# A change to a kernel

A Trainium2 kernel in raw Bass. Each change is traced through the code before it is run; then its result is given, and at the end why.

## The inputs

From the reference program:

~~~python
D_MODEL = 1024
BATCH = 1
SEQ = 256
DEPTH = 2
GRID_W = 64
CTX_LEN = 256
NORM_EPS = 1e-6
ROPE_THETA = 10000.0
Q_BLOCK = 128
GDN_HEADS = 8
GDN_DK = 64
GDN_DV = 64
GDN_CONV = 5
GDN_CHUNK = 64
GDN_QK_W = GDN_HEADS * GDN_DK
GDN_V_W = GDN_HEADS * GDN_DV
MLA_HEADS = 8
MLA_NOPE = 64
MLA_ROPE = 32
MLA_V = 64
MLA_Q_LORA = 256
MLA_KV_LORA = 128
NA_HEADS = 8
NA_DIM = 64
NA_WIN_H = 8
NA_WIN_W = 16
NA_W = NA_HEADS * NA_DIM
GQA_HEADS = 8
GQA_KV_HEADS = 2
GQA_DIM = 64
D_FF = -(-(8 * D_MODEL) // (3 * 256)) * 256
EVEN_SPLITS = (2 * GDN_QK_W + GDN_V_W, GDN_V_W, 2 * GDN_HEADS, 2 * GDN_HEADS, MLA_Q_LORA, MLA_KV_LORA, MLA_ROPE)
ODD_SPLITS = (NA_W, NA_W, NA_W, GQA_HEADS * GQA_DIM, GQA_KV_HEADS * GQA_DIM, GQA_KV_HEADS * GQA_DIM)
IN_EVEN = sum(EVEN_SPLITS)
IN_ODD = sum(ODD_SPLITS)
MIX_EVEN = GDN_V_W + MLA_HEADS * MLA_V
MIX_ODD = NA_W + GQA_HEADS * GQA_DIM
N_EVEN = (DEPTH + 1) // 2
N_ODD = DEPTH // 2
HEAD_DIM = 64
ATTN_WIDTH = D_MODEL // 2
KV_HEADS = 2
def setup_inputs(seed=0):
    out = dict(first_inputs(seed))
    for name, value in second_inputs(seed + 1).items():
        if name != "x":
            out[name + "_2"] = value
    return out
def setup_inputs(seed=0):
    import zlib
    import numpy as np
    out = dict(_drawn_inputs(seed))
    spreads = {}
    factors = {'mla_q_norm': 4.703,
     'mla_kv_norm': 2.98,
     'na_rpb': 12.351,
     'gqa_q_norm': 4.458,
     'gqa_k_norm': 4.477,
     'conv_ln_b_2': 4.665,
     'gdn_out_norm': 2.921}
    for name, (base, spread) in spreads.items():
        noise = np.random.default_rng([zlib.crc32(name.encode()), seed]).standard_normal(out[name].shape)
        drawn = base * np.exp(spread * noise) if base else spread * noise
        out[name] = jnp.asarray(drawn.astype(out[name].dtype))
    for name, factor in factors.items():
        out[name] = (out[name] * factor).astype(out[name].dtype)
    return out
~~~

## The kernel

This version passes the check below. Parts that the changes do not touch are left out, as marked.

~~~python
from contextlib import ExitStack
from dataclasses import dataclass
import concourse.bass as bass
from concourse import mybir
import numpy as np
F32 = mybir.dt.float32
I32 = mybir.dt.int32
ALU = mybir.AluOpType
ACT = mybir.ActivationFunctionType
AX = mybir.AxisListType.X
P = 128
D = 1024
KT = D // P
S = 256
# ... lines 15 to 38 left out
def pack_tiles(w, tiles, rows=None):
# ... lines 40 to 181 left out
    at, out = 0, {}
# ... lines 183 to 212 left out
        self.sem, self.n = sem, 0
    def reserve(self, k):
        b = self.n
        self.n += k
        return b
def need(eng, deps):
    for sig, count in deps:
        if count > 0:
            eng.wait_ge(sig.sem, count)
class Plan:
    ENGINES = ("sync", "gpsimd", "scalar", "vector", "tensor")
    def __init__(self, nc, ctx, const_at, vector_at, n_blocks):
# ... lines 225 to 232 left out
        self.psum = ctx.enter_context(nc.psum_tensor("banks", [P, 8, 512], F32))
# ... lines 234 to 238 left out
    def sbuf(self, name, n, dt=F32):
        return self.ctx.enter_context(self.nc.sbuf_tensor(name, [P, n], dt))[:, :]
    def counter(self, name):
        if name not in self.counters:
            self.counters[name] = Counter(self.ctx.enter_context(self.nc.semaphore(name)))
        return self.counters[name]
    def c(self, name):
        at, n = self.const_at[name]
        return self.const[:, at:at + n]
    def v(self, name):
        at, n = self.vector_at[name]
        return self.vec[:, at:at + n]
    def bank(self, n, width=512):
        return self.psum[:, n, 0:width]
# ... lines 253 to 269 left out
    def in_turn(self, eng, name):
        sig = self.steps[name]
        def step(ins):
            sig.n += 1
            ins.then_inc(sig.sem, 1)
            eng.wait_ge(sig.sem, sig.n)
            return ins
        return step
def matmul_stage(K, n_m, n_k, rhs, T, evac, deps, who=None, k_ready=None, rows=None, banks=(0, 1, 2, 3), squares=False):
    who = who or (lambda m: "scalar")
    made, out = K.counter("products"), {e: K.counter(f"taken_out_by_{e}") for e in ("scalar", "vector")}
    b = made.reserve(n_m)
    after = []
# ... lines 283 to 290 left out
    def sum_squares(dve):
        for m in range(1, n_m):
# ... lines 293 to 295 left out
            dve.tensor_tensor(out=K.sums[:, 0:T], in0=K.sums[:, 0:T], in1=K.square[:, m % 2, 0:T], op=ALU.add).then_inc(added.sem, 1)
    def square(act, m, ps):
        if m >= 3:
            act.wait_ge(added.sem, sb + m - 2)
        return act.activation(K.square[:, m % 2, 0:T] if m else K.sums[:, 0:T], ps, ACT.Square)
    def tensor(pe):
        need(pe, deps)
        for m in range(n_m):
# ... lines 304 to 306 left out
            for k in range(n_k):
# ... lines 308 to 310 left out
                mm = pe.matmul(K.psum[lo:hi, banks[m % nb], 0:T], K.block(first[m] + k)[:, lo:hi], rhs(k), start=(k == 0), stop=(k == n_k - 1))
            mm.then_inc(made.sem, 1)
    def taker(mine):
        def program(eng):
            for m in range(n_m):
                if who(m) == mine:
                    lo, hi = rows(m) if rows else (0, P)
                    eng.wait_ge(made.sem, b + m + 1)
                    ins = evac(eng, m, K.psum[lo:hi, banks[m % nb], 0:T])
                    if squares:
                        ins = square(eng, m, K.psum[lo:hi, banks[m % nb], 0:T])
# ... lines 322 to 325 left out
    K.add(tensor=tensor, scalar=taker("scalar"), vector=sum_squares if squares else taker("vector"))
# ... lines 327 to 331 left out
    return list(last.values())
def token_stage(K, n_k, width, lhs, n_t, evac, deps, banks=(0, 1, 2, 3)):
    made, out = K.counter("products"), K.counter("taken_out_by_scalar")
    b, e = made.reserve(1), out.reserve(n_t)
    n = -(-width // P)
    first = K.next_blocks(n_k * n, (made, b + 1))
    def tensor(pe):
        need(pe, deps)
        for k in range(n_k):
            K.arrived(pe, first + k * n)
            for t in range(n_t):
                mm = pe.matmul(K.bank(banks[t], width), lhs(k, t), K.block(first + k * n, n)[:, 0:width], start=(k == 0), stop=(k == n_k - 1))
        mm.then_inc(made.sem, 1)
    def scalar(act):
        act.wait_ge(made.sem, b + 1)
        for t in range(n_t):
# ... lines 348 to 397 stand in the diff
    nt = T // P
    total, root, inverse = K.psum[:, 4, 0:nt], K.token_root[:, 0:nt], K.token_inverse[:, 0:nt]
    def scalar(act):
        act.wait_ge(summed.sem, su + 1)
        act.activation(root, total, ACT.Sqrt, bias=K.c("eps"), scale=1.0 / D).then_inc(rooted.sem, 1)
    def tensor(pe):
        need(pe, deps)
        for t in range(nt):
            mm = pe.matmul(total[:, t:t + 1], sums[:, t * P:t * P + P], K.c("ones")[:, 0:1], start=True, stop=True)
        mm.then_inc(summed.sem, 1)
        pe.wait_ge(inverted.sem, iv + 1)
        for t in range(nt):
            mm = pe.matmul(K.bank(5)[:, t * P:t * P + P], inverse[:, t:t + 1].to_broadcast([P, P]), K.c("ident"), start=True, stop=True)
        mm.then_inc(spread.sem, 1)
    def vector(dve):
        dve.wait_ge(rooted.sem, ro + 1)
        dve.reciprocal(inverse, root).then_inc(inverted.sem, 1)
        dve.wait_ge(spread.sem, sp + 1)
        apply(dve, 0, K.bank(5, T), lambda ins: ins.then_inc(applied.sem, 1))
    K.add(scalar=scalar, tensor=tensor, vector=vector)
    return applied, ap, [(applied, ap + KT)]
def root_table(K):
    K.add(scalar=lambda act: act.activation(K.spare, K.c("eps"), ACT.Sqrt))
def modulated_norm(K, h, T, lo, gain, shift, out, deps, src_ready=None, beside=None):
# ... lines 422 to 434 stand in the diff
        return (lambda k: [(applied, ap + k + 1)]), ready
    def scalar(act):
        for k in range(KT):
            act.wait_ge(applied.sem, ap + k + 1)
            for hf in halves:
                o = hf * S - lo
                ins = act.activation(out[:, k, o:o + S], out[:, k, o:o + S], ACT.Identity, bias=shift(k, hf))
            ins.then_inc(shifted.sem, 1)
    K.add(scalar=scalar)
    return (lambda k: [(shifted, b + k + 1)]), [(shifted, b + KT)]
def residual(K, h, T, lo, y, gain, deps):
    halves = range(lo // S, 2)
    def apply(dve, g, r, emit):
        marks = K.steps["vector"]
        for k in range(KT + 1):
            if k < KT:
                for hf in halves:
                    o = hf * S - lo
                    ins = dve.scalar_tensor_tensor(out=y[:, k, o:o + S], in0=y[:, k, o:o + S], scalar=gain(k, hf), in1=r[:, o:o + S], op0=ALU.mult, op1=ALU.mult)
                ins.then_inc(marks.sem, 1)
                marks.n += 1
            if k:
                dve.wait_ge(marks.sem, marks.n - (k < KT))
                emit(dve.tensor_tensor(out=h[:, k - 1, lo:lo + T], in0=h[:, k - 1, lo:lo + T], in1=y[:, k - 1, 0:T], op=ALU.add))
    applied, ap, ready = token_norm(K, K.sums[:, 0:T], T, apply, deps)
    return ready, lambda k: [(applied, ap + k + 1)]
class Modulation:
    def __init__(self, K, layer, n, silu, mod, product_bank, turned_bank, row=None, split=None, first_bank=None):
        self.K, self.layer, self.n, self.silu, self.mod = K, layer, n, silu, mod
        self.banks, self.split, self.first_bank = (product_bank, turned_bank), split or KT, first_bank
        self.sig = [K.counter(x) for x in ("mod_product", "mod_kept", "mod_turned", "mod_added")]
        self.at = [x.reserve(m) for x, m in zip(self.sig, (KT, 2 if split else 1, 1, 1))]
# ... lines 467 to 469 left out
        self.row = K.root[:, self.at[1] % 2, :] if row is None else row
    def reserve(self, lo, hi):
        for k in range(lo, hi):
            self.first.append(self.K.next_blocks(16, (self.sig[0], self.at[0] + k + 1)))
# ... lines 474 to 480 left out
    def keep_second(self, dve):
        need(dve, self.after(0))
        need(dve, self.first_kept())
        dve.tensor_tensor(out=self.row, in0=self.row, in1=self.K.bank(self.banks[0]), op=ALU.add).then_inc(self.sig[1].sem, 1)
    def product(self, pe, lo=0, hi=KT):
        if lo == 0:
            need(pe, self.K.silu_ready)
        for k in range(lo, hi):
            for j in range(4):
                self.K.arrived(pe, self.first[k] + 4 * j)
                o = self.K.psum[32 * j:32 * j + 32, self.first_bank if k < self.split < KT else self.banks[0], :]
                mm = pe.matmul(o, self.silu[:, k, :], self.K.block(self.first[k] + 4 * j, 4), start=(k in (0, self.split)), stop=(k in (self.split - 1, KT - 1)))
            mm.then_inc(self.sig[0].sem, 1)
    def keep(self, act):
# ... lines 495 to 497 left out
        act.activation(self.row, self.K.bank(self.banks[0]), ACT.Copy).then_inc(self.sig[1].sem, 1)
# ... lines 499 to 503 left out
    def add(self, dve):
        need(dve, self.after(2))
        bias = self.K.v("b_mod").rearrange("p (l n j m) -> p l n j m", l=2, n=3, j=4)[:, self.layer, self.n]
        two = self.K.bank(self.banks[1]).rearrange("p (m j c x) -> p j m c x", m=4, j=4, c=2)[:, :, :, :, 0]
        out = self.mod[:, self.layer, 16 * self.n:16 * self.n + 16, :].rearrange("p (j m) c -> p j m c", j=4)
        dve.tensor_tensor(out=out, in0=two, in1=bc(bias, 3, 2), op=ALU.add).then_inc(self.sig[3].sem, 1)
def first_norm(K, h, piece, gains, gain, shift, out, tokens_ready, rest_of_constants):
    counts = {"squared": KT, "summed": 1, "rooted": 1, "row_inverses": 1, "n_unit": KT, "n_gains": 1, "n_by_scalar": KT // 2, "n_by_vector": KT // 2}
    sg = {n: K.counter(n) for n in counts}
    at = {n: sg[n].reserve(c) for n, c in counts.items()}
    r = K.inverse[:, 0, :]
    halves = lambda k: [(out[:, k, hf * S:hf * S + S], gain(k, hf), shift(k, hf)) for hf in range(2)]
    def tensor(pe):
        piece.product(pe, 0, 3)
        for k in range(KT):
            pe.wait_ge(sg["squared"].sem, at["squared"] + k + 1)
            mm = pe.matmul(K.bank(5), K.c("ones"), out[:, k, :], start=(k == 0), stop=(k == KT - 1))
        mm.then_inc(sg["summed"].sem, 1)
        piece.product(pe, 3, KT)
        piece.turn(pe)
    def scalar(act):
        need(act, tokens_ready)
        for k in range(KT):
            act.activation(out[:, k, :], h[:, k, :], ACT.Square).then_inc(sg["squared"].sem, 1)
        act.wait_ge(sg["summed"].sem, at["summed"] + 1)
        act.activation(r, K.bank(5), ACT.Sqrt, bias=K.c("eps"), scale=1.0 / D).then_inc(sg["rooted"].sem, 1)
# ... lines 530 to 537 left out
    def vector(dve):
        dve.wait_ge(sg["rooted"].sem, at["rooted"] + 1)
        dve.reciprocal(r, r).then_inc(sg["row_inverses"].sem, 1)
        dve.wait_ge(sg["row_inverses"].sem, at["row_inverses"] + 1)
# ... lines 542 to 545 left out
        gains(dve, K.in_turn(dve, "vector")).then_inc(sg["n_gains"].sem, 1)
# ... lines 547 to 552 left out
    K.add(tensor=tensor, scalar=scalar, vector=vector)
    return lambda k: [(sg[("n_by_vector", "n_by_scalar")[k % 2]], at[("n_by_vector", "n_by_scalar")[k % 2]] + k // 2 + 1)]
def gain_stage(K, deps, todo):
    sig = K.counter("gains")
    b = sig.reserve(1)
    def vector(dve):
        need(dve, deps)
        todo(dve, K.in_turn(dve, "vector")).then_inc(sig.sem, 1)
    K.add(vector=vector)
# ... lines 562 to 570 left out
def attention_stage(K, rounds, outs, deps, buf, beside=None):
# ... lines 572 to 574 left out
    sg = {x: K.counter(x) for x in names}
    at = {x: sg[x].reserve(c) for x, c in names.items()}
# ... lines 577 to 580 left out
    maximum, total, inverse = small[:, 0:4], small[:, 4:8], small[:, 8:12]
# ... lines 582 to 590 left out
        ins = eng.tensor_copy(o, ps) if by[i] else eng.activation(o, ps, ACT.Copy)
        ins.then_inc(kept[by[i]].sem, 1)
    def tensor(pe):
# ... lines 594 to 617 left out
        def spread_inverse(r):
            pe.wait_ge(sg["row_inverses"].sem, at["row_inverses"] + r + 1)
# ... lines 620 to 624 left out
            mm.then_inc(sg["spread_inverses"].sem, 1)
# ... lines 626 to 644 left out
    def scalar(act):
        def exponent(i):
# ... lines 647 to 650 left out
            act.activation(prob[:, i % 4, 0:x.n], K.bank(i % 4, x.n), ACT.Exp, bias=maximum[:, i % 4:i % 4 + 1],
                           accum_out=total[:, i % 4:i % 4 + 1]).then_inc(sg["probabilities"].sem, 1)
        for r in range(len(rounds) + 1):
# ... lines 654 to 658 left out
            if r and r % 4 == 0:
                g = r // 4
                act.wait_ge(sg["spread_inverses"].sem, at["spread_inverses"] + r)
# ... lines 662 to 664 left out
    def vector(dve):
        for r in range(len(rounds) + 2):
# ... lines 667 to 672 left out
            if r < len(rounds):
                dve.wait_ge(sg["probabilities"].sem, at["probabilities"] + 2 * r + 2)
                if r >= 2:
                    dve.wait_ge(sg["spread_inverses"].sem, at["spread_inverses"] + r - 1)
                s = 2 * r % 4
                dve.reciprocal(inverse[:, s:s + 2], total[:, s:s + 2]).then_inc(sg["row_inverses"].sem, 1)
# ... lines 679 to 687 left out
    K.add(tensor=tensor, scalar=scalar, vector=vector)
    return [(sg["group_out"], at["group_out"] + len(outs))]
def rope_stage(K, items, rot, T, deps, tmp):
# ... lines 691 to 693 left out
    def tensor(pe):
        need(pe, deps)
        for i, (x, lo, hi, *_) in enumerate(items):
            if i >= 2:
                pe.wait_ge(done.sem, e + i - 1)
            pe.matmul(K.psum[lo:hi, 4 + i % 2, 0:T], rot[lo:hi, lo:hi], x, start=True, stop=True).then_inc(turned.sem, 1)
    def vector(dve):
        step = K.in_turn(dve, "vector")
        need(dve, deps)
        for i, (x, lo, hi, cos, sin, out) in enumerate(items):
# ... lines 704 to 710 left out
    K.add(tensor=tensor, vector=vector)
    return [(done, e + n)]
class TokenProjection:
# ... lines 714 to 716 left out
    def __init__(self, K, x, n_k, token_sums, weight_sums, y, k_ready, groups, ahead=1, half=1, turned=(5, 6, 7, 3), junk=None, sets_free=(), banks=None, behind=None):
        self.K, self.n, self.k_ready, self.groups = K, n_k // 2, k_ready, groups
# ... lines 719 to 722 left out
        self.bank = {i: K.bank(b) for i, b in (banks or self.BANK).items()}
        n = self.n
        counts = {"f_weights": n, "f_tokens": len(groups), "f_products": n + 5, "f_first": 1, "f_quarters": 4}
        self.sg = {c: K.counter(c) for c in counts}
        self.at = {c: self.sg[c].reserve(x) for c, x in counts.items()}
# ... lines 728 to 733 left out
    def reserve_tail(self):
        counts = {"squared": 4, "summed": 1, "rooted": 2, "row_inverses": 2, "taken_out_by_vector": 3, "taken_out_by_scalar": 1, "turned": KT, "applied": KT}
# ... lines 736 to 744 left out
        K, sg = self.K, self.sg
# ... lines 746 to 751 left out
        step = K.in_turn(dve, name)
# ... lines 753 to 755 left out
        step(dve.tensor_tensor(out=t1, in0=b12, in1=b11, op=ALU.subtract))
        step(dve.tensor_tensor(out=t2, in0=b22, in1=t1, op=ALU.subtract))
        dve.tensor_tensor(out=t4, in0=b21, in1=t2, op=ALU.subtract).then_inc(sg["f_weights"].sem, 1)
    def add_tokens(self, dve, g, name="vector"):
        lo, hi = self.groups[g]
        need(dve, self.k_ready(2 * hi - 1))
        step = self.K.in_turn(dve, name)
        a11, a12, a21, a22 = (a[:, lo:hi] for a in (self.a11, self.a12, self.a21, self.a22))
        s1, s2, s4 = self.s[g]
        step(dve.tensor_tensor(out=s1, in0=a21, in1=a22, op=ALU.add))
        step(dve.tensor_tensor(out=a21, in0=a11, in1=a21, op=ALU.subtract))
        step(dve.tensor_tensor(out=s2, in0=s1, in1=a11, op=ALU.subtract))
# ... lines 768 to 771 left out
        K, n = self.K, self.n
# ... lines 773 to 786 left out
        return pe.matmul(self.bank[i], left, b, start=(p == 0), stop=(p == n - 1))
    def pairs(self, pe, lo, hi, banks_free=None):
# ... lines 789 to 813 left out
                mm = pe.transpose(self.tile(k)[:, half * P:half * P + P], self.y[:, 2 * half + k // 4, k % 4 * P:k % 4 * P + P], self.K.c("ident"))
# ... lines 815 to 823 left out
    def roots(self, act):
        sg, y = self.sg, self.y
        sums, partial, root = self.K.token_sum, self.K.token_partial, self.K.token_root[:, 0:2]
        for j, q in enumerate((0, 3, 2, 1)):
# ... lines 828 to 830 left out
            act.activation(self.junk[:, j % 2], y[:, q], ACT.Square, accum_out=sums[:, q:q + 1]).then_inc(sg["squared"].sem, 1)
            if j >= 2:
# ... lines 833 to 835 left out
                act.activation(root[:, half:half + 1], sums[:, q:q + 1], ACT.Sqrt, bias=partial[:, half:half + 1], scale=1.0 / D).then_inc(sg["rooted"].sem, 1)
    def scale_second(self, act):
        sg, y, inverse = self.sg, self.y, self.K.token_inverse[:, 0:2]
        need(act, [self.hit("row_inverses", 2)])
        act.activation(y[:, 1], y[:, 1], ACT.Copy, scale=inverse[:, 0:1]).then_inc(sg["taken_out_by_scalar"].sem, 1)
    def combine(self, dve):
        sg, y, bank = self.sg, self.y, self.bank
        sums, partial = self.K.token_sum, self.K.token_partial
        step = self.K.in_turn(dve, "vector")
# ... lines 845 to 857 left out
        dve.tensor_scalar(partial, sums[:, 0:4:3], 1.0 / D, EPS, ALU.mult, ALU.add).then_inc(sg["summed"].sem, 1)
        need(dve, [self.final(3)])
        add(1, 1, 3).then_inc(sg["f_quarters"].sem, 1)
    def scale(self, dve):
        sg, y = self.sg, self.y
        root, inverse = self.K.token_root[:, 0:2], self.K.token_inverse[:, 0:2]
        for half in (1, 0):
            iv = inverse[:, half:half + 1]
            need(dve, [self.hit("rooted", 2 - half)])
            dve.reciprocal(iv, root[:, half:half + 1]).then_inc(sg["row_inverses"].sem, 1)
# ... lines 868 to 870 left out
    def residual(self, dve, h, gain, tiles):
        lo = self.half * S
        for k in tiles:
            need(dve, [self.hit("turned", k // 2 * 2 + 2)])
            x = h[:, k, lo:lo + S]
            dve.scalar_tensor_tensor(out=x, in0=self.tile(k), scalar=gain(k, self.half), in1=x, op0=ALU.mult, op1=ALU.add).then_inc(self.sg["applied"].sem, 1)
# ... lines 877 to 888 left out
        K = self.K
        K.add(tensor=tensor, scalar=self.norm, vector=vector)
# ... lines 891 to 897 left out
        self.K, self.u, self.gk, self.gv = K, u, gk, gv
        self.made = K.counter("products")
        self.at = self.made.reserve(2)
# ... lines 901 to 932 left out
        K = self.K
# ... lines 934 to 938 left out
        K.add(tensor=lambda pe: self.keys(pe, S, K.bank(7)).then_inc(made.sem, 1), scalar=scalar)
        return [(out, o + 1)]
    def late_values(self, banks_free):
        K = self.K
# ... lines 943 to 953 left out
        K.add(tensor=tensor, scalar=scalar)
        return [(out, o + 1)]
class WideOut:
    def __init__(self, K, R, mix, piece):
        self.K, self.piece, self.u = K, piece, R.u.rearrange("p (k n) -> p k n", k=KT)
        area = Area(R.arena[:, 0:14848])
        weight_sums = [[area.get(512) for _ in range(4)] for _ in range(2)]
        groups = [(0, 2), (2, 4)]
        first, second = (by_group([area.get(4, P) for _ in range(3)], groups) for _ in range(2))
        banks = {1: 0, 2: 1, 3: 2, 4: 4, 5: 5, 6: 6, 7: 7}
# ... lines 964 to 971 left out
    def shift(self, act, tiles):
        for k in tiles:
            need(act, [(self.unit, self.unit_at + k + 1)])
            act.activation(self.u[:, k, 0:S], self.u[:, k, 0:S], ACT.Identity, bias=self.next_shift(k, 0)).then_inc(self.shifted.sem, 1)
    def run(self, h, gain, next_gain, next_shift, attention_done):
        K, a, b, u, piece = self.K, self.a, self.b, self.u, self.piece
        a.reserve_tail()
        counts = {"squared": KT, "summed": 1, "rooted": 1, "n_unit": KT, "shifted": KT}
        sg = {c: K.counter(c) for c in counts}
        at = {c: sg[c].reserve(x) for c, x in counts.items()}
# ... lines 982 to 984 left out
        root, inverse = K.root[:, 0, 0:S], K.inverse[:, 0, 0:S]
        def tensor(pe):
# ... lines 987 to 1021 left out
            def sums(pe):
# ... lines 1023 to 1025 left out
                mm.then_inc(sg["summed"].sem, 1)
# ... lines 1027 to 1031 left out
        def scalar(act):
# ... lines 1033 to 1037 left out
            for k in range(KT):
                act.activation(self.squares[:, k], h[:, k, 0:S], ACT.Square).then_inc(sg["squared"].sem, 1)
            b.take_first(act)
            need(act, [hit("summed", 1)])
            act.activation(root, K.bank(3, S), ACT.Sqrt, bias=K.c("eps"), scale=1.0 / D).then_inc(sg["rooted"].sem, 1)
# ... lines 1043 to 1078 left out
        K.add(tensor=tensor, scalar=scalar, vector=vector)
        return (lambda k: [hit("shifted", k + 1)]), *b.done()
class WideDown:
    GROUPS = [(0, 4), (4, 8), (8, 11)]
    def __init__(self, K, R, wide, hidden, n_k, weight_sums, quarters):
        self.K, self.wide, self.u = K, wide, R.u.rearrange("p (k n) -> p k n", k=KT)
# ... lines 1085 to 1092 left out
        ready = lambda k: wide.ready(k)
# ... lines 1094 to 1100 left out
    def run(self, h, gain, next_gain, next_shift, banks_free, keys):
        K, a, b, u, n = self.K, self.a, self.b, self.u, self.a.n
        a.reserve_tail()
        counts = {"squared": KT, "summed": 1, "rooted": 1, "applied": KT, "shifted": KT}
        sg = {c: K.counter(c) for c in counts}
        at = {c: sg[c].reserve(x) for c, x in counts.items()}
        b.reserve_tail()
        hit = lambda name, i: (sg[name], at[name] + i)
        root, inverse = K.root[:, 0, 0:S], K.inverse[:, 0, 0:S]
        banks = {1: [a.hit("f_first", 1)], 2: [a.hit("f_quarters", 1)], 3: [a.hit("f_quarters", 4)]}
# ... lines 1111 to 1122 left out
            mm.then_inc(sg["summed"].sem, 1)
# ... lines 1124 to 1132 left out
                act.activation(self.squares[:, k], h[:, k, 0:S], ACT.Square).then_inc(sg["squared"].sem, 1)
            need(act, [hit("summed", 1)])
            act.activation(root, K.bank(3, S), ACT.Sqrt, bias=K.c("eps"), scale=1.0 / D).then_inc(sg["rooted"].sem, 1)
# ... lines 1136 to 1159 left out
                dve.scalar_tensor_tensor(out=u[:, k, 0:S], in0=h[:, k, 0:S], scalar=next_gain(k, 0), in1=inverse, op0=ALU.mult, op1=ALU.mult).then_inc(sg["applied"].sem, 1)
# ... lines 1161 to 1165 left out
        K.add(tensor=tensor, scalar=scalar, vector=vector)
        return (lambda k: [hit("shifted", k + 1)]), *b.done()
def feed_forward(K, u, T, n_f, hidden, tmp, deps, k_ready, parts):
# ... lines 1169 to 1190 left out
    groups = [(lo, min(lo + 4, n_f // 2)) for lo in range(0, n_f // 2, 4)]
    sums, weight_sums, y = parts
# ... lines 1193 to 1203 left out
    K.add(tensor=tensor, scalar=scalar, vector=vector)
    return down, [(mixed, h + n_f)]
class WideFeedForward:
    H = KT // 2
    def __init__(self, K, u, n_f, hidden, token_sums, sums, quarters, first_out):
        self.K, self.u, self.n = K, u, n_f
        self.hidden, self.t, self.s, self.z, self.p1 = hidden, token_sums, sums, quarters, first_out
        counts = {"f_weights": n_f, "f_tokens": 4, "f_products": n_f, "f_first": n_f, "f_quarters": n_f, "f_gate": n_f // 2, "f_hidden": n_f // 2}
        self.sg = {c: K.counter(c) for c in counts}
        self.at = {c: self.sg[c].reserve(x) for c, x in counts.items()}
# ... lines 1214 to 1223 left out
        K, sg, at = self.K, self.sg, self.at
# ... lines 1225 to 1228 left out
        step = K.in_turn(dve, "vector")
# ... lines 1230 to 1232 left out
        step(dve.tensor_tensor(out=s1, in0=a21, in1=a22, op=ALU.add))
        step(dve.tensor_tensor(out=s2, in0=s1, in1=a11, op=ALU.subtract))
# ... lines 1235 to 1240 left out
        K, sg, at, H, u, n = self.K, self.sg, self.at, self.H, self.u, self.n
# ... lines 1242 to 1326 left out
        K.add(tensor=tensor, scalar=scalar, vector=vector)
# ... lines 1328 to 1350 left out
    sg = {n: K.counter(n) for n in per}
    at = {n: sg[n].reserve(c * NP) for n, c in per.items()}
# ... lines 1353 to 1587 left out
        step = K.in_turn(dve, "vector")
        need(dve, deps)
        ident = bc(K.c("ident64"), 1, 8)
# ... lines 1591 to 1668 left out
    K.add(tensor=tensor, scalar=scalar, vector=vector, gpsimd=gpsimd)
    return [(sg[n], at[n] + per[n] * NP) for n in ("g_o_out", "g_uw_out")] + fills[-1].after(3)
def even_projections(K, R, u, k_ready, qkvT, gate, qd, kvd, kpe, ktok, vtok, pads, conv, narrow, low_squares):
    G = R.gate
# ... lines 1673 to 1675 left out
    NF = 19
    counts = {"e_gates": 1, "e_product": NF, "e_taken": NF, "e_cleared": 1, "e_conv": 12, "e_silu": 12, "e_square": 8, "e_sum": 8, "e_root": 8,
              "e_unit": 8, "e_turned": 8, "e_turn_out": 8, "e_narrow": 1, "e_spread": 1, "e_key": 1, "e_shifted": 1, "e_soft": 1, "e_decay": 1,
              "e_cumsum": 1, "e_diff": 1, "e_factors": 1, "e_last": 1, "e_rows": 1, "e_small": 2, "e_low_square": 2, "e_low_sum": 2, "e_low_root": 2, "e_low": 2}
    sg = {n: K.counter(n) for n in counts}
    at = {n: sg[n].reserve(c) for n, c in counts.items()}
# ... lines 1682 to 1913 left out
    ready = [(sg[n], at[n] + counts[n]) for n in ("e_last", "e_factors", "e_key", "e_unit", "e_turn_out")]
    return ready, [(sg["e_low"], at["e_low"] + 2)], last
def output_norm(K, O, gate, deps):
    squared, summed, rooted, done = (K.counter(n) for n in ("o_square", "o_sum", "o_root", "o_gated"))
    sq, su, ro = (c.reserve(4) for c in (squared, summed, rooted))
# ... lines 1919 to 1943 left out
def even_mixer(K, R, u, k_ready, mod_pieces):
    T = T2
# ... lines 1946 to 1951 left out
    G = R.gate
    ya = Area(R.y)
    B = {"ktok": ya.get(4, 512), "vtok": ya.get(4, 512)}
# ... lines 1955 to 1980 left out
    ready = projected + [(zero, z + 1)]
    pairs = (((0, 0), (1, 1)), ((0, 1), (1, 0)), ((0, 2), (1, 3)), ((0, 3), (1, 2)))
    ready = delta_stage(K, B, G, pairs, [mod_pieces.pop(0)(6, 7) for _ in pairs], last_gate, ready)
    assert not mod_pieces
    O = B["O"]
    gdn_ready, rooted, normalise = output_norm(K, O, gate, ready)
# ... lines 1987 to 1992 left out
    ready = latent_up(K, qd, kvd, kpe, q, k, values, tmp, ready + low_ready, rooted, normalise)
# ... lines 1994 to 2000 left out
    ready = attention_stage(K, rounds, outs, ready, buf, lambda dve, r: normalise(dve, r + 8))
    return ready + gdn_ready
def latent_up(K, qd, kvd, kpe, q, k, values, tmp, deps, banks_free, normalise):
    counts = {"l_products": 13, "l_taken": 16, "l_key_turned": 1, "l_key": 1, "l_turned": 4, "l_roped": 4}
# ... lines 2005 to 2090 left out
def head_norms(K, gq, gk, scaled_gain, tmp, squares_made):
    counts = {"h_sums": 1, "h_roots": 1, "h_normed": 2, "h_turned": 1, "h_roped": 1}
# ... lines 2093 to 2097 left out
    def sums(pe):
# ... lines 2099 to 2101 left out
        pe.matmul(K.bank(6), K.c("halves"), K.inverse[:, 1], start=True, stop=True).then_inc(sg["h_sums"].sem, 1)
    def scalar(act):
        act.wait_ge(sg["h_sums"].sem, at["h_sums"] + 1)
        act.activation(flat, K.psum[:, 4:6, :].rearrange("p i n -> p (i n)"), ACT.Sqrt, bias=K.c("eps"), scale=1.0 / 64)
        act.activation(K.inverse[:, 0], K.bank(6), ACT.Sqrt, bias=K.c("eps"), scale=1.0 / 64).then_inc(sg["h_roots"].sem, 1)
# ... lines 2107 to 2111 left out
    def vector(dve):
# ... lines 2113 to 2119 left out
        dve.scalar_tensor_tensor(out=gk[:, 0], in0=gk[:, 0], scalar=K.v("gqa_k_norm"), in1=K.inverse[:, 0], op0=ALU.mult, op1=ALU.mult).then_inc(sg["h_normed"].sem, 1)
# ... lines 2121 to 2138 left out
def odd_mixer(K, R, B, keys, u, deps, k_ready, table_loaded, ahead):
# ... lines 2140 to 2156 left out
    rounds = [Round(q=lambda j, i=i, t=t: nq[part(j), i, t * P:t * P + P], k=lambda j, i=i: nk[part(j), i, :],
                    v=lambda j, kt, i=i: nv[:, kt, 64 * (2 * i + j):64 * (2 * i + j) + 64], n=T2,
                    bias=lambda j, i=i, t=t: table[:, 2 * i + j, t, :], place="mirror") for i in range(4) for t in range(2)]
# ... lines 2160 to 2163 left out
def bias_load(K, R, rpb, deps):
    loaded = K.counter("bias_loaded")
    lb = loaded.reserve(16 * 4 * HEADS)
    def gpsimd(pool):
        need(pool, deps)
        for r in range(4):
            for h in range(HEADS):
                src = bass.AP(rpb.tensor, rpb.offset + (h * 15 + 7 - r) * 31 + 15 - 63, [[1, 64], [31, 4], [1, 64]])
                pool.dma_start(R.table[64 * (r % 2):64 * (r % 2) + 64, h, r // 2, :].rearrange("p (a b) -> p a b", a=4), src).then_inc(loaded.sem, 16)
# ... lines 2173 to 2185 left out
def position_tables(K, R, deps):
# ... lines 2187 to 2203 left out
    def scalar(act):
# ... lines 2205 to 2207 left out
        act.activation(R.dsa_cos, quarter, ACT.Sin, bias=K.c("half_pi"), scale=-1.0).then_inc(b.sem, 1)
    K.add(vector=vector, scalar=scalar)
    return [(b, sb + 1)]
def sparse_mixer(K, R, layer, u, deps, k_ready, ahead):
# ... lines 2212 to 2237 left out
    counts = {"in_product": len(tiles), "in_taken": len(tiles), "in_cleared": 1, "in_rotated": 8, "in_roped": 8, "in_dots": 8, "in_relu": 8,
# ... lines 2239 to 2353 left out
    def scalar(act):
# ... lines 2355 to 2379 left out
        for m in range(len(tiles)):
            take(m)
            if m == 12:
                act.wait_ge(sg["in_centred"].sem, at["in_centred"] + 1)
                act.activation(K.square[:, 0:2, 0:S], xc, ACT.Square).then_inc(sg["in_squared"].sem, 1)
# ... lines 2385 to 2389 left out
            elif m == 14:
                act.wait_ge(sg["in_variance"].sem, at["in_variance"] + 1)
                act.activation(K.root[:, 0, 0:S], K.bank(7, S), ACT.Sqrt, bias=K.c("ln_eps"), scale=1.0 / 256).then_inc(sg["in_root"].sem, 1)
# ... lines 2393 to 2411 left out
    def vector(dve):
# ... lines 2413 to 2451 left out
        def normalise():
            dve.wait_ge(sg["in_root"].sem, at["in_root"] + 1)
            step(dve.reciprocal(K.inverse[:, 0, 0:S], K.root[:, 0, 0:S]))
            dve.tensor_tensor(out=xc, in0=xc, in1=bc(K.inverse[:, 0, 0:S], 1, 2), op=ALU.mult).then_inc(sg["in_normed"].sem, 1)
# ... lines 2456 to 2487 left out
    ready = [(sg[n], at[n] + counts[n]) for n in ("in_masks", "in_roped", "in_taken", "in_small_out")]
    part = lambda j: slice(64 * j, 64 * j + 64)
    rounds = [Round(q=lambda j, i=i, t=t: q[part(j), i, t * P:t * P + P], k=lambda j, t=t: kk[part(j), 0, 0:P * (t + 1)],
                    v=lambda j, kt: values[:, kt, 64 * j:64 * j + 64], n=P * (t + 1),
                    bias=lambda j, t=t: mask[:, t, 0:P * (t + 1)]) for t in range(2) for i in range(4)]
# ... lines 2493 to 2496 left out
def program(nc, weights, const, vectors, x, p_in, rows, rpb, positions, out, const_at, vector_at, n_blocks):
    with ExitStack() as ctx:
# ... lines 2499 to 2529 left out
        def load(act):
            act.dma_start(K.vec, vectors).then_inc(vectors_loaded.sem, 16)
            for dst, src in ((h.rearrange("p k n -> p (k n)"), x), (K.const[:, 0:n_first], const[:, 0:n_first])):
                act.dma_start(dst, src).then_inc(loaded.sem, 16)
        def rest_of_constants(act):
            for dst, src in ((K.const[:, n_first:], const[:, n_first:]), (R.rows, rows.to_broadcast([P, 32])), (R.positions, positions.to_broadcast([P, S]))):
                act.dma_start(dst, src).then_inc(constants_loaded.sem, 16)
# ... lines 2537 to 2580 left out
        class OutProjection:
# ... lines 2582 to 2586 left out
            def ahead(self, ready):
# ... lines 2588 to 2591 left out
                def sums(pool):
# ... lines 2593 to 2598 left out
            def run(self, gain, r):
                self.last += r
                to = self.to
                def sums(dve):
# ... lines 2603 to 2612 left out
        for layer in range(2):
# ... lines 2614 to 2638 left out
            else:
# ... lines 2640 to 2644 left out
                r, tiles = down.run(h, gain(layer, 3), r)
        lat = h[:, :, S:T2]
        pT = R.u[:, KT * S:KT * S + 4 * S].rearrange("p (l k n) -> p l k n", l=2, k=2)
        p_ready = K.counter("ple_loaded")
        pb = p_ready.reserve(16)
        r0 = r
        def load_p(pool):
            need(pool, r0)
            pool.dma_start(pT, p_in).then_inc(p_ready.sem, 16)
# ... lines 2654 to 2657 left out
        for layer in range(2):
            def plain(name, layer=layer):
                return lambda k, hf: K.v(name)[:, 8 * layer + k:8 * layer + k + 1]
            kr, _ = modulated_norm(K, h, S, S, plain("norm_mix_pre"), None, u2, [], tiles)
            wo = OutProjection(R.mix2, [(0, 2), (2, 4)], 2, (R.arena[:, SPARSE_ATTENTION:],))
            r = sparse_mixer(K, R, layer, u2, r, kr, wo.ahead)
# ... lines 2664 to 2675 left out
            groups = [(4 * g, 4 * g + 4) for g in range(4)]
            down = TokenProjection(K, hidden, FF2 // P, by_group(token_sums, groups), weight_sums, token_y, lambda k, qb=qb: [(sqd, qb + k + 1)], groups)
            def squares(dve, base=base, hidden=hidden, down=down):
                for m in range(FF2 // P):
                    dve.wait_ge(made.sem, base + m + 1)
                    dve.tensor_tensor(out=hidden[:, m, :], in0=hidden[:, m, :], in1=hidden[:, m, :], op=ALU.mult).then_inc(sqd.sem, 1)
                    if m == FF2 // P - 2:
                        down.add_weights(dve, 0)
                    if m % 8 == 7:
                        down.add_tokens(dve, m // 8)
                down.add_weights(dve, 1)
            K.add(vector=squares)
            root_table(K)
            r, tiles = down.run(h, plain("norm_mlp_post"), r)
            r = matmul_stage(K, KT, KT, lambda k: lat[:, k, :], S, lambda e, m, ps: e.activation(y2[:, m, :], ps, ACT.Sigmoid), [], k_ready=tiles)
            root_table(K)
            def embed(dve, m, ps):
                K.in_turn(dve, "vector")(dve.tensor_tensor(out=y2[:, m, :], in0=y2[:, m, :], in1=ps, op=ALU.mult))
# ... lines 2694 to 2700 stand in the diff
            need(sp, final)
            sp.dma_start(out, lat).then_inc(stored.sem, 16)
            sp.wait_ge(stored.sem, 16)
        assert K.taken == n_blocks, (K.taken, n_blocks)
        block = ctx.enter_context(nc.Block())
        @block.sync
        def _(sp):
            for c in range(K.n_chunks):
                if c >= RING:
                    need(sp, [K.last_use[c - RING]])
                sp.dma_start(K.ring[:, c % RING, :], weights[c]).then_inc(K.chunk_arrived[c % RING].sem, 16)
            store(sp)
        @block.gpsimd
        def _(pool):
            for s in K.programs:
                if "gpsimd" in s:
# ... lines 2717 to 2732 left out
def kernel(**inputs):
    import concourse.bacc as bacc
    from concourse.bass_utils import run_bass_kernel_spmd
    x = {k: np.asarray(v) for k, v in inputs.items()}
# ... lines 2737 to 2742 left out
    const_at, n_const = layout({k: v.shape[1] for k, v in parts.items()})
# ... lines 2744 to 2749 left out
    pT = np.ascontiguousarray(x["p_2"][:, 0].reshape(2, S, 2, P).transpose(3, 0, 2, 1))
    rows = np.concatenate([x["gdn_a_log"][0][:, EVEN_ODD].reshape(1, 16), x["gdn_dt_bias"][0][:, EVEN_ODD].reshape(1, 16)], 1)
    arrays = {"weights": weights, "const": const, "vectors": vectors, "tokens": xT, "ple": pT, "rows": np.ascontiguousarray(rows),
              "rpb": np.ascontiguousarray(x["na_rpb"][0]), "positions": np.ascontiguousarray(x["positions_2"])}
    nc = bacc.Bacc("TRN2", target_bir_lowering=False, num_devices=1)
    args = [nc.dram_tensor("in_" + k, a.shape, mybir.dt.from_np(a.dtype), kind="ExternalInput").ap() for k, a in arrays.items()]
# ... lines 2756 to 2760 left out
~~~

## The check

Each version is built for the chip and then run in the instruction-level simulator with its race detector on. The run must end, and the outputs must be finite and agree with the reference within bounds. A version can fail by a data race, a semaphore race, a deadlock, NaN or inf, wrong values, a read of memory that it has not written, or a refusal by the build. The simulator fills memory that was never written with NaN and refuses most reads of bytes that still belong to an earlier tile.

## Change 1, to the kernel above

~~~diff
--- before.py
+++ after.py
@@ -348,50 +348,41 @@
             evac(act, t, K.bank(banks[t], width)).then_inc(out.sem, 1)
     K.add(tensor=tensor, scalar=scalar)
     return [(out, e + n_t)]
-def scale_stage(K, groups, T, lhs, scale, apply, deps, eps="eps", n_apply=None, src_ready=None, sums=None):
-    squared, summed, rooted, applied = (K.counter(n) for n in ("squared", "summed", "rooted", "applied"))
-    n = 1 if sums is not None else sum(len(g) for g in groups)
-    square = K.square if T > S else K.square.rearrange("p i (j n) -> p (i j) n", n=S)
+def row_norm(K, tiles, apply, deps, n_apply, src_ready):
+    n, nt = len(tiles), S // P
+    counts = {"squared": n, "summed": n, "rooted": 1, "row_inverses": 1, "spread_inverses": 1, "applied": n_apply}
+    sg = {c: K.counter(c) for c in counts}
+    at = {c: sg[c].reserve(x) for c, x in counts.items()}
+    square = K.square.rearrange("p i (j n) -> p (i j) n", n=S)
     n_square = square.shape[1]
-    sq, su, ro = squared.reserve(n if sums is None else 0), summed.reserve(n), rooted.reserve(len(groups))
-    ap = applied.reserve(n_apply or len(groups))
+    total, root, inverse = K.psum[:, 1:5:3, 0], K.token_root[:, 0:nt], K.token_inverse[:, 0:nt]
     def scalar(act):
         need(act, deps)
-        i = 0 if sums is None else 1
-        for g, tiles in enumerate(groups):
-            for t, src in enumerate(tiles if sums is None else []):
-                if src_ready:
-                    need(act, src_ready(t))
-                if i >= n_square:
-                    act.wait_ge(summed.sem, su + i - n_square + 1)
-                act.activation(square[:, i % n_square, 0:T], src, ACT.Square).then_inc(squared.sem, 1)
-                i += 1
-            act.wait_ge(summed.sem, su + i)
-            if g >= 2:
-                act.wait_ge(applied.sem, ap + (g - 1) * (n_apply or len(groups)) // len(groups))
-            act.activation(K.root[:, g % 2, 0:T], K.bank(4 + g % 2, T), ACT.Sqrt, bias=K.c(eps), scale=scale).then_inc(rooted.sem, 1)
+        for i, src in enumerate(tiles):
+            if src_ready:
+                need(act, src_ready(i))
+            if i >= n_square:
+                act.wait_ge(sg["summed"].sem, at["summed"] + i - n_square + 1)
+            act.activation(square[:, i % n_square], src, ACT.Square).then_inc(sg["squared"].sem, 1)
+        act.wait_ge(sg["summed"].sem, at["summed"] + n)
+        act.activation(root, total, ACT.Sqrt, bias=K.c("eps"), scale=1.0 / D).then_inc(sg["rooted"].sem, 1)
     def tensor(pe):
-        if sums is not None:
-            need(pe, deps)
-            pe.matmul(K.bank(4, T), lhs, sums, start=True, stop=True).then_inc(summed.sem, 1)
-            return
-        i = 0
-        for g, tiles in enumerate(groups):
-            if g >= 2:
-                pe.wait_ge(rooted.sem, ro + g - 1)
-            for t in range(len(tiles)):
-                pe.wait_ge(squared.sem, sq + i + 1)
-                pe.matmul(K.bank(4 + g % 2, T), lhs, square[:, i % n_square, 0:T], start=(t == 0), stop=(t == len(tiles) - 1)).then_inc(summed.sem, 1)
-                i += 1
+        for i in range(n):
+            pe.wait_ge(sg["squared"].sem, at["squared"] + i + 1)
+            for t in range(nt):
+                mm = pe.matmul(K.psum[:, 1 + 3 * t, 0:1], square[:, i % n_square, t * P:t * P + P], K.c("ones")[:, 0:1], start=(i == 0), stop=(i == n - 1))
+            mm.then_inc(sg["summed"].sem, 1)
+        pe.wait_ge(sg["row_inverses"].sem, at["row_inverses"] + 1)
+        for t in range(nt):
+            mm = pe.transpose(K.bank(4)[:, t * P:t * P + P], inverse[:, t:t + 1].to_broadcast([P, P]), K.c("ident"))
+        mm.then_inc(sg["spread_inverses"].sem, 1)
     def vector(dve):
-        step = K.in_turn(dve, "vector")
-        for g in range(len(groups)):
-            dve.wait_ge(rooted.sem, ro + g + 1)
-            r = K.inverse[:, g % 2, 0:T]
-            step(dve.reciprocal(r, K.root[:, g % 2, 0:T]))
-            apply(dve, g, r, lambda ins: ins.then_inc(applied.sem, 1))
+        dve.wait_ge(sg["rooted"].sem, at["rooted"] + 1)
+        dve.reciprocal(inverse, root).then_inc(sg["row_inverses"].sem, 1)
+        dve.wait_ge(sg["spread_inverses"].sem, at["spread_inverses"] + 1)
+        apply(dve, K.bank(4, S), lambda ins: ins.then_inc(sg["applied"].sem, 1))
     K.add(scalar=scalar, tensor=tensor, vector=vector)
-    return applied, ap, [(applied, ap + (n_apply or len(groups)))]
+    return sg["applied"], at["applied"], [(sg["applied"], at["applied"] + n_apply)]
 def token_norm(K, sums, T, apply, deps):
     summed, rooted, inverted, spread, applied = (K.counter(n) for n in ("summed", "rooted", "row_inverses", "spread_inverses", "applied"))
     su, ro, iv, sp, ap = summed.reserve(1), rooted.reserve(1), inverted.reserve(1), spread.reserve(1), applied.reserve(KT)
@@ -422,13 +413,13 @@
     shifted = K.counter("shifted")
     b = shifted.reserve(KT)
     halves = range(lo // S, 2) if T == T2 or lo else range(2)
-    def apply(dve, g, r, emit):
+    def apply(dve, r, emit):
         for k in range(KT):
             for hf in halves:
                 o = hf * S - lo
                 ins = dve.scalar_tensor_tensor(out=out[:, k, o:o + S], in0=h[:, k, hf * S:hf * S + S], scalar=gain(k, hf), in1=r[:, o:o + S], op0=ALU.mult, op1=ALU.mult)
             emit(ins)
-    applied, ap, ready = scale_stage(K, [[h[:, k, lo:lo + T] for k in range(KT)]], T, K.c("ones"), 1.0 / D, apply, deps, n_apply=KT, src_ready=src_ready)
+    applied, ap, ready = row_norm(K, [h[:, k, lo:lo + T] for k in range(KT)], apply, deps, KT, src_ready)
     if beside:
         K.add(**beside)
     if shift is None:
@@ -2694,7 +2685,7 @@
                 return dve.tensor_tensor(out=lat[:, m, :], in0=lat[:, m, :], in1=y2[:, m, :], op=ALU.add)
             embedded = K.counter("taken_out_by_vector")
             tiles = lambda k, base=embedded.n: [(embedded, base + k + 1)]
-            r = matmul_stage(K, KT, 2, lambda k, layer=layer: pT[:, layer, k, :], S, embed, r + [(p_ready, pb + 16)], who=lambda m: "vector")
+            r = matmul_stage(K, KT, 2, lambda k, layer=layer: pT[:, layer, k, :], S, embed, r + [(p_ready, pb + 16)], who=lambda m: "vector", banks=(0, 2, 3, 5))
         stored = K.counter("stored")
         final = r
         def store(sp):
~~~

### Trace

1. Inventory.
- Hunk 1 replaces `scale_stage` with `row_norm`. It drops `K.root`, `K.inverse`, the group loop and the `in_turn` step. It adds `total = K.psum[:, 1:5:3, 0]` (banks 1 and 4, column 0), `K.token_root[:, 0:2]`, `K.token_inverse[:, 0:2]`, two transposes into bank 4 columns 0..255, and counters `row_inverses` and `spread_inverses`. The width is fixed at S = 256.
- Hunk 2: `apply` loses `g`, and `modulated_norm` calls `row_norm`.
- Hunk 3: the embed `matmul_stage` moves from banks (0, 1, 2, 3) to (0, 2, 3, 5).

2. Shapes and arithmetic. S // P = 2, so nt = 2. The slice 1:5:3 gives indices 1 and 4, and the integer 0 removes the last dimension, leaving [128, 2]; `root` and `inverse` are [128, 2] as well. The summing matmul has stationary `square[:, i % n_square, t*P:t*P+P]` [128, 128] and moving `K.c("ones")[:, 0:1]` [128, 1], so its output [128 tokens, 1] is the column sum for each token. For t = 0 the bank is 1, for t = 1 it is 4, the same order as `total`. Scale 1/D with eps gives the RMS. Transposing `inverse[:, t:t+1].to_broadcast([P, P])` gives out[j, p] = inverse[p], a row repeated on every partition. `apply` then reads r[:, 0:256] when lo = S, because o = 1*256 - 256 = 0. The values are right.

3. Are two open accumulation groups clearing each other's written bits? At i = 0 both t have start=True, at i = 1..6 neither, and at i = 7 stop. The Trainium skill's PSUM page says a first matmul clears the bits of its whole bank in the quadrants written. The groups sit in banks 1 and 4, not in one bank, so i = 0, t = 1 leaves bank 1's bits alone. This resolves the suspicion.

4. Operand rules. ScalarE reads PSUM fp32 across two banks, with a free step of 1536 elements; `head_norms` reads banks 4:6 in one activation, and the skill's advanced-details page says one instruction may read several banks. The transpose output is fp32 from fp32. A broadcast stationary stands in `token_norm`'s matmul, and a step of 0 is an ordinary read pattern. In `scalar_tensor_tensor` only in1 is in PSUM, since `h` is in SBUF, so the limit of one PSUM tensor input is kept. The gain is a pointer scalar.

5. Semaphores by hand, with base 0. Scalar squares i = 0..3 into slots 0..3, if `K.square` holds 2 x 512. At i = 4 it waits `summed` >= 1, posted by the t = 1 matmul of i = 0; matmuls complete in program order, so both reads of slot 0 are over. At i = 7 the wait is 4. The root waits `summed` >= 8. Tensor waits `squared` 1..8 and posts `summed` 8 times. Vector waits `rooted` 1 and posts `row_inverses` 1. Tensor then transposes and posts `spread_inverses` 1. Vector applies and posts `applied` 8 times, matching n_apply = KT. No cycle exists: each wait points to an earlier link of the chain.

6. Does the transpose overwrite bank 4 column 0 while ScalarE reads it? The read ends before `rooted`, vector waits on that, and tensor waits on `row_inverses`. The line `pe.wait_ge(sg["row_inverses"].sem, ...)` settles it. Column 0 carries a set bit from the sums, but a transpose overwrites rather than adding a partial sum in this use.

7. Bank 1 is newly written. Who read it last? Before the norm of the second sparse layer stands the embed stage. The vector engine reads its banks while tensor already sums: `src_ready=tiles` releases k = 0 after `embedded` + 1. With the old (0, 1, 2, 3), embed m = 1 and m = 5 would be in bank 1 and collide. With (0, 2, 3, 5), m = 0..7 goes 0, 2, 3, 5, 0, 2, 3, 5, so neither 1 nor 4 is touched. The sigmoid stage used bank 1 for m = 1 and 5, and embed needs `r`, all of its evacuations.

8. Is bank 5 free for embed? `turned=(5, 6, 7, 3)` holds tiles that `residual` reads. The sigmoid matmul waits `k_ready=tiles` for all eight `applied` values before embed, so those reads are finished. The bank reuse wait inside `matmul_stage` (lines 304 to 306) is left out; it indexes by `nb`, and the count remains four.

9. The norm after a `TokenProjection`. The first sum waits a square of a tile whose `applied` was posted. That follows `turned`, which follows the scaled y, which follows `combine`'s reads of the product banks. Tiles still being read are in 5, 6, 7 and 3 by default, disjoint from 1 and 4. Where hidden constructions pass another `turned`, the printed lines do not show it.

10. `K.token_root` and `K.token_inverse`. Earlier readers are `scale` and `scale_second`; their outputs are transposed before `applied`, so the new writes come later. Previous `row_norm` transposes read `inverse` before `spread_inverses`, which that vector program waited on. In `token_norm`, the same chain holds.

11. Shared counters. `summed` is posted by vector in `combine` and by tensor here; the first tensor post follows `src_ready(0)`, itself after `combine`. `row_inverses` comes from vector and `spread_inverses` from tensor everywhere printed. Reservations follow the order in which stages are added.

12. Bank 4 now stays live through `apply`, where earlier r was in SBUF. Could a following product write bank 4 after only `applied` 1? A `matmul_stage` with default banks starts in bank 0 and its m = 0 waits all k, so `applied` 8 arrives before m = 1. With those banks 4 is not used at all. `sparse_mixer` and the wide feed-forward choose banks in lines left out (2239 to 2353, 1214 to 1223). A tile started there in bank 4 on k = 0 would conflict; this cannot be decided from the printed lines.

13. Removed names and widths. `scale_stage` has no other call in the printed lines. A caller of `modulated_norm` with T = T2 would break the fixed S, but the printed call has T = S and lo = S; callers in 2614 to 2638 are not shown. Dropping `in_turn` removes both its increment and its wait; the reciprocal's result reaches readers through `row_inverses`.

14. Weighing. No printed line produces a fault. The separate banks for the sums, the embed banks and the two new counters fit together. The riskiest access is the long read of bank 4 in `apply` beside the next stage's early products; for `matmul_stage` successors it is closed by the default `banks=(0, 1, 2, 3)`. For the overlap with embed, `banks=(0, 2, 3, 5)` closes the bank 1 write. The remaining risk is a bank conflict in an unseen stage, and the forecast is a pass.

Verdict before the run: it passes the check (chance of passing: 77 in 100).

### Result

The version passed the check. It also gave the right result on a Trainium2 chip.

## Why change 1 passed

A near version failed with a data race:

~~~text
PsumBankConflict: PSUM bank conflict (core 0): DVE READ(banks) and the earlier PE WRITE(banks) both use PSUM bank 1, partitions 0-31, and nothing orders them: the earlier instruction is PE instruction #6537 and engine DVE is only synchronized with PE instructions through #6528.
Prior Instruction I-15168 :  PE Matmult wait:S[squared]>=99 out=[dt.float32@banks_set+512:[[4096, 128], [1, 1]]] in=[dt.float32@constants_set:[[4164, 128], [1, 1]], dt.float32@squares_set+512:[[1024, 128], [1, 128]]] start_tensor_calc=False stop_tensor_calc=False tile_size=(128, 128) tile_position=(0, 0) 
[cut]
~~~

From that version to this one:

~~~diff
--- before.py
+++ after.py
@@ -2686,5 +2686,5 @@
             embedded = K.counter("taken_out_by_vector")
             tiles = lambda k, base=embedded.n: [(embedded, base + k + 1)]
-            r = matmul_stage(K, KT, 2, lambda k, layer=layer: pT[:, layer, k, :], S, embed, r + [(p_ready, pb + 16)], who=lambda m: "vector")
+            r = matmul_stage(K, KT, 2, lambda k, layer=layer: pT[:, layer, k, :], S, embed, r + [(p_ready, pb + 16)], who=lambda m: "vector", banks=(0, 2, 3, 5))
         stored = K.counter("stored")
         final = r
~~~

The most fragile place is bank 1. The old `scale_stage` summed this norm in bank 4, which embed's default `banks=(0, 1, 2, 3)` never used. `row_norm` now writes `K.psum[:, 1 + 3 * t, 0:1]`, banks 1 and 4. Its squares start tile by tile through `src_ready=tiles`: `squared` i needs only `embedded` i + 1, so the sums overlap embed's later evacuations on the vector engine.

In the near version, embed's m = 5 used bank 1. The message names a PE write with output `banks_set+512` (bank 1, t = 0) and input `squares_set+512` (slot 2), with both flags False, so i = 2 or 6. PE #6528 to #6537 is nine matmuls: m = 6 and 7 give four, i = 0 and 1 give four, and i = 2, t = 0 is the ninth. So the DVE read is likely embed's m = 5, which waits only for its own product, while i = 2's own chain (`squared`, then `src_ready`) needs only three finished embeddings.

`banks=(0, 2, 3, 5)` takes embed off banks 1 and 4, so no such pair is left. The rule is in the message and in the Trainium skill's PSUM page: two engines on one bank and quadrant must be ordered, whatever the columns. This version also gave the right result on a chip.

The trace in hindsight. Step 7 decided it: it found the early release and embed's new banks. One claim there is false: "embed m = 1 and m = 5 would be in bank 1 and collide". Both sit in bank 1, but only m = 5 can collide, because its matmuls reuse bank 1 only after m = 1 is taken out and precede the norm's sums on PE. Its reuse wait is in a left-out part. The other counts hold: `summed` waits of 1, 4 and 8, and banks 0, 2, 3, 5 twice over. The pass settles, for the version as run, the doubts left open in steps 9, 12 and 13 about other `turned` banks, early bank 4 writers and callers with T = T2. Step 8 rested on a left-out reuse wait.

To carry over. When a norm's sums move to another PSUM bank and start tile by tile behind an earlier stage, list the banks which that stage's later tiles are still read from, and require a disjoint set or a wait on the last read.
